# A change to a kernel

A Trainium2 kernel in raw Bass. Each change is traced through the code before it is run; then its result is given, and at the end why.

## The inputs

From the reference program:

~~~python
D_MODEL = 1024
BATCH = 1
SEQ = 256
DEPTH = 2
D_FF = 2816
GDN_HEADS = 8
GDN_DK = 128
GDN_DV = 128
GDN_CONV = 4
CHUNK = 64
CNV_CH = 1024
CNV_K = 31
W_Q = GDN_HEADS * GDN_DK
W_K = GDN_HEADS * GDN_DK
W_V = GDN_HEADS * GDN_DV
W_Z = GDN_HEADS * GDN_DV
W_BETA = GDN_HEADS
W_A = GDN_HEADS
W_GLU = 2 * CNV_CH
W_GATE = 2 * D_MODEL
SPLITS = [int(s) for s in np.cumsum([W_Q + W_K + W_V, W_Z, W_BETA, W_A, W_GLU])]
P_IN = W_Q + W_K + W_V + W_Z + W_BETA + W_A + W_GLU + W_GATE
RMS_EPS = 1e-6
LN_EPS = 1e-5
DEPTH_2 = 4
N_MIXERS = 3
N_GLA = (DEPTH_2 + 2) // 3
N_MLA = (DEPTH_2 + 1) // 3
N_CONV = DEPTH_2 // 3
ALPHA = (2 * DEPTH_2) ** 0.25
BETA = (8 * DEPTH_2) ** -0.25
PLE_DIM = 256
D_FF_2 = 4 * D_MODEL
MAX_OFFSET = 4096
GLA_HEADS = 4
GLA_DK = D_MODEL // 2 // GLA_HEADS
GLA_DV = D_MODEL // GLA_HEADS
GLA_GATE_RANK = 16
GLA_TAU = 16.0
GLA_HK = GLA_HEADS * GLA_DK
GLA_HV = GLA_HEADS * GLA_DV
GLA_IN = 2 * GLA_HK + GLA_HV + D_MODEL + GLA_GATE_RANK
MLA_V = 128
def setup_inputs(seed=0):
    out = dict(first_inputs(seed))
    for name, value in second_inputs(seed + 1).items():
        if name != "x":
            out[name + "_2"] = value
    return out
def setup_inputs(seed=0):
    import zlib
    import numpy as np
    out = dict(_drawn_inputs(seed))
    spreads = {}
    factors = {'ffn1_norm_pre': 3.005,
     'ffn1_norm_post': 4.3,
     'mix_norm_post': 3.378,
     'gdn_norm_w': 4.89,
     'cnv_pw1_b': 4.12,
     'cnv_ln_g': 4.02,
     'cnv_ln_b': 4.433,
     'cnv_b_o': 2.833,
     'ffn2_norm_pre': 5.16,
     'ffn2_norm_post': 7.564,
     'gla_b_gate_2': 8.0,
     'gla_norm_g_2': 8.0,
     'mla_q_norm_2': 8.0,
     'mla_kv_norm_2': 8.0}
    for name, (base, spread) in spreads.items():
        noise = np.random.default_rng([zlib.crc32(name.encode()), seed]).standard_normal(out[name].shape)
        drawn = base * np.exp(spread * noise) if base else spread * noise
        out[name] = __import__('jax').numpy.asarray(drawn.astype(out[name].dtype))
    for name, factor in factors.items():
        out[name] = (out[name] * factor).astype(out[name].dtype)
    return out
~~~

## The kernel

This version passes the check below. Parts that the changes do not touch are left out, as marked.

~~~python
from contextlib import ExitStack
import numpy as np
import concourse.bass as bass
from concourse import mybir
F32 = mybir.dt.float32
F32R = mybir.dt.float32r
I32 = mybir.dt.int32
ALU = mybir.AluOpType
ACT = mybir.ActivationFunctionType
AX = mybir.AxisListType
P = 128
D = 1024
SEQ = 256
NT = SEQ // P
KC = D // P
# ... lines 16 to 29 left out
LH, LDV = 4, 256
# ... lines 31 to 34 left out
KINDS = ["gla", "mla", "conv", "gla"]
# ... lines 36 to 38 left out
class Columns:
    def __init__(self):
        self.at, self.n, self.parts = {}, 0, []
    def add(self, name, key, count):
        self.at[key] = self.n
        self.parts.append((name, key, count))
# ... lines 45 to 155 left out
    slot, before, turn, after = [], [], [], []
# ... lines 157 to 178 left out
def stage_list():
    s, prev = [], "x_in"
    r = 0
    for i in range(L1):
        for part in ("ffn1", "mix", "ffn2"):
# ... lines 184 to 186 left out
            if part == "mix":
                s += [("z", tag), ("glu", tag, i), ("project16", tag), ("qkv", tag, i), ("mixer", tag, i),
                      ("gdn_out", tag, i, r), ("project", tag + ".cnv", 4, None),
                      ("blend", tag),
                      ("turn", tag + ".o", None), ("project", tag + ".out", 4, f"ffn2.{i}"),
# ... lines 192 to 197 left out
    for i, kind in enumerate(KINDS):
        tag, mlp, ple = f"{kind}.{i}", f"mlp.{i}", f"ple.{i}"
        then = f"{KINDS[i + 1]}.{i + 1}" if i + 1 < L2 else None
        s += [("begin", tag, prev, None), (kind, tag, i // 3), ("project", tag + ".out", 4, mlp), ("ln", tag, r, mlp),
              ("begin", mlp, tag, None), ("ffn", mlp, FF2_N, 4, None), ("ln", mlp, r + 1, ple),
              ("ple_product", ple), ("begin", ple, mlp, None), ("project", ple + ".g", 0, then), ("ple", ple, i, then)]
# ... lines 204 to 229 left out
        both = [group(t, g) for g in range(GROUPS)]
# ... lines 231 to 237 left out
def interleave(main, side, at):
# ... lines 239 to 241 left out
    for n, _ in enumerate(main):
# ... lines 243 to 257 left out
    def up(self, name, *keys, by=1):
        sem = self.sem(name)
        self.count[name] += by
        for key in keys:
            self.at[name, key] = self.count[name]
        return sem, by
    def reached(self, name, key):
        return self.sem(name), self.plan[name, key] if self.plan else 1
def emit(nc, io, plan, last=None):
# ... lines 267 to 273 left out
    with ctx:
        sg = Signals(nc, ctx, plan)
        up, when = sg.up, sg.reached
        def sb(name, shape, dt=F32, stack=ctx):
            return stack.enter_context(nc.sbuf_tensor(name, shape, dt))
# ... lines 279 to 281 left out
        w_lo = sb("w_lo_part", [P, NS_IN, UW], F32R)
        x = sb("x_res", [P, NT, D])
        xn = sb("xn", [P, NT, D])
        h_hi = sb("h_hi_part", [P, KC, SEQ], F32R)
        h_lo = sb("h_lo_part", [P, KC, SEQ], F32R)
# ... lines 287 to 325 left out
        c_hi = sb("conv_hi_part", [P, KC, SEQ], F32R, m1)
        c_lo = sb("conv_lo_part", [P, KC, SEQ], F32R, m1)
# ... lines 328 to 363 left out
        S = [lst[:, :, :], ld[:, :, :], tokens_last(la[:, :, :])]
        def level_of(n):
            return (n + 1) % 2
        gln = sb("gla_norm", [P, 1, LDV], F32, m2)
        m2.close()
        m3 = ExitStack()
        mw3 = ExitStack()
        mcn = sb("mcn", [P, NT, 512], F32, mw3)
        angle = sb("mla_angle", [P, SEQ], F32, mw3)
        posi = sb("posi", [P, SEQ], I32, mw3)
        turns = sb("mla_turns", [P, SEQ], F32, mw3)
        red = sb("mla_reduced", [P, SEQ], F32, mw3)
        mkr = sb("mkr", [P, SEQ], F32, mw3)
        mnorm = sb("mla_norm", [P, 1, 512], F32, mw3)
        mw3.close()
        msc = [sb("msc0", [P, MH, P], F32, m3), sb("msc1", [P, MH, SEQ], F32, m3)]
        mc3 = ExitStack()
        mc_hi = sb("mc_hi_part", [P, 4, SEQ], F32R, mc3)
        mc_lo = sb("mc_lo_part", [P, 4, SEQ], F32R, mc3)
        mc3.close()
        mpT = [sb("mpT0", [P, MH, 1, P], F32, m3), sb("mpT1", [P, MH, NT, P], F32, m3)]
        mkrT = sb("mkrT", [P, SEQ], F32, m3)
        mqnT = sb("mqnT", [P, MH, SEQ], F32, m3)
        mknT = sb("mknT", [P, MH, SEQ], F32, m3)
        mqrT = sb("mqrT", [P, MH, SEQ], F32, m3)
        mv = sb("mv", [P, NT, D], F32, m3)
        rope = sb("rope", [P, SEQ], F32, m3)
        invf = sb("invf", [P, 3], F32, m3)
        mrow = sb("mla_masked", [1, P + 4 * CH], F32, m3)
        mst = sb("mst", [P, 4, NT, MH], F32, m3)
        HEADS = [[[0, 2, 4, 6], [1, 3, 5, 7]], [[0, 2], [1, 3], [4, 6], [5, 7]]]
        SCORE_BANK = [[2, 3], [6, 7, 4, 5]]
        m3.close()
        m4 = ExitStack()
        cpad = sb("cpad", [P, KC, 2 + SEQ], F32, m4)
        sb("cpad_gap", [P, 112], F32, m4)
# ... lines 400 to 405 stand in the diff
        wx_raw = sb("wx_raw", [P, NS - NS_IN, UW], F32, wx)
        wx_hi = sb("wx_hi_part", [P, NS - NS_IN, UW], F32R, wx)
        wx_lo = sb("wx_lo_part", [P, NS - NS_IN, UW], F32R, wx)
        wx.close()
        def raw_of(s):
            return w_raw[:, s, :] if s < NS_IN else wx_raw[:, s - NS_IN, :]
        def hi_of(s):
            return w_hi[:, s, :] if s < NS_IN else wx_hi[:, s - NS_IN, :]
        def lo_of(s):
            return w_lo[:, s, :] if s < NS_IN else wx_lo[:, s - NS_IN, :]
        def unit_norm(u):
            kind, w, i, k = UNITS[u][:4]
            return [col((w[:4], i), k), col((w[:4], i), k + 1)] if kind == "G" and w.startswith("ffn") else None
        ps = ctx.enter_context(nc.psum_tensor("ps", [P, 8, BANK], F32))
        def acc(bank, t):
            return ps[:, bank + 2 * t:bank + 2 * t + 2, :].rearrange("p a b -> p (a b)")
        def heads_in(bank):
            return ps[:, bank, :].rearrange("p (h k) -> p h k", k=P)
        def pair(bank):
# ... lines 425 to 430 stand in the diff
            n = 2 * t + b if tag.startswith(("gla", "mix")) else 2 * (1 - t) + b
            return ps[:, n, :].rearrange("p (c s) -> p c s", s=P)
        def z_bank(t, b):
            return ps[:, 4 + b if t else 3 * b, :].rearrange("p (c s) -> p c s", s=P)
        def gdn_acc(t):
            return ps[:, 0:4:3, :] if t else ps[:, 1:3, :]
        def hid_bank(c, b):
            return ps[:, 2 * (c % 2) + b, :].rearrange("p (c s) -> p c s", s=SEQ)
        def col(key, n):
            at = COLS.at[key] + n
            return cols[:, at:at + 1]
        def wide(ap, n):
            return ap.rearrange("p (a b) -> p a b", b=1).to_broadcast([P, ap.shape[1], n])
        def slot_of(h):
            return (h % 2) * (MH // 2) + h // 2
        def over(ap, n):
            return ap.rearrange("p (a b) -> p a b", a=1).to_broadcast([P, n, ap.shape[1]])
        def by_chunk(ap):
            return ap.rearrange("p (a b) -> p a b", b=CH)
        block = ctx.enter_context(nc.Block())
        @block.sync
        def _(sp):
            def unit_in(u):
                s = SLOT[u]
                if BEFORE[u] is not None:
                    sp.wait_ge(sg.sem("w_lo"), BEFORE[u] + 1)
                    if s >= NS_IN and any(NARROW[BEFORE[u]:u]):
                        mix = f"mix.{sum(NARROW[n] and not NARROW[n + 1] for n in range(u)) - 1}"
                        sp.wait_ge(*when("y", (mix + ".y", NT - 1, GROUPS - 1)))
                sp.dma_start(raw_of(s), io["weights"][u]).then_inc(w_in[s], 16)
            sp.dma_start(x[:, 0, :], io["x"][:, 0]).then_inc(sg.sem("x_in0"), 16)
            sp.dma_start(const[:, C_ID, :], io["const"][:, C_ID]).then_inc(sg.sem("ident_in"), 16)
            sp.dma_start(cols[:, 0:KC], io["cols"][:, 0:KC]).then_inc(sg.sem("norm_in"), 16)
            unit_in(0)
            unit_in(1)
            sp.dma_start(x[:, 1, :], io["x"][:, 1]).then_inc(sg.sem("x_in1"), 16)
# ... lines 467 to 479 left out
        def _(pe):
# ... lines 481 to 486 left out
                pe.wait_ge(sg.sem("w_lo"), u + 1)
                return SLOT[u]
            def feature_chunk(s, out, hi, lo, k_n, first=0, ready=None):
                for k in range(k_n):
                    if ready:
                        pe.wait_ge(*when("h_lo", (ready, 1, k // 4)))
                    b = slice((first + k) * P, (first + k + 1) * P)
                    mm(out, hi_of(s)[:, b], hi[:, k, :], k == 0, False)
                    mm(out, hi_of(s)[:, b], lo[:, k, :], False, False)
                    last_ = mm(out, lo_of(s)[:, b], hi[:, k, :], False, k == k_n - 1)
                return last_
# ... lines 498 to 529 left out
                for c in range(4):
                    last_ = nc.tensor.transpose(turned_bank(t, b)[:, c, :], src[:, t, (4 * b + c) * P:(4 * b + c + 1) * P], ident)
                last_.then_inc(*up("turned", (tag, t, b)))
            def begin_tile(tag, t):
                begin_half(tag, t, 0)
                begin_half(tag, t, 1)
            def begin(tag, prev, key):
                if prev == "x_in":
                    begin_tile(tag, 0)
            def begin_at(nxt):
                if nxt is None or nxt.startswith("mix"):
                    return None
                return 2 if nxt.startswith("mlp") else 0
            def last_mm(tag, bank, slot, t, n, hi, lo, end):
                tok, c = slice(t * P, (t + 1) * P), slice(n * BANK, (n + 1) * BANK)
                out = ps[:, bank + 2 * t + n, :]
                mm(out, hi[:, tok], hi_of(slot)[:, c], False, False)
                mm(out, hi[:, tok], lo_of(slot)[:, c], False, False)
                return mm(out, lo[:, tok], hi_of(slot)[:, c], False, end)
            def last_units(tag, bank, parts, nxt):
                slots = []
                for t, n in ((t, n) for t in range(NT) for n in range(2)):
                    end = t == NT - 1 and n == 1
                    for j, (hi, lo, ready) in enumerate(parts):
                        if t == 0 and n == 0:
                            if ready:
                                pe.wait_ge(*when(*ready))
                            slots.append(next_unit())
                        if end and begin_at(nxt) is not None and 0 <= j - begin_at(nxt) < 2:
                            begin_half(nxt, 0, j - begin_at(nxt))
                        if end and tag.endswith(".cnv") and j in (1, 2):
                            turn_half(tag[:-4] + ".o", 0, j - 1)
                        last_ = last_mm(tag, bank, slots[j], t, n, hi, lo, j == LAST - 1)
                        if end:
                            last_.then_inc(*up("w_used", *([("product", tag)] if j == LAST - 1 else [])))
                    if not end:
# ... lines 566 to 576 stand in the diff
                    main, slots, first = tag[:-2], [], 4
                    for t in range(NT):
                        pe.wait_ge(*when("evacuated", (main, t)))
                        pe.wait_ge(*when("h_lo", (main, t, 0)))
                        for k in range(4):
                            if t == 0:
                                slots.append(next_unit())
                            if t == 0 and k == 3:
                                begin_tile(main, 1)
                            last_ = row_chunk(slots[k], out, h_hi[:, k, :], h_lo[:, k, :], 0, k == 0, False, tiles=[t])
                            if t == 1:
                                last_.then_inc(*up("w_used"))
                    pe.wait_ge(*when("h_lo", (main, 1, 1)))
                if tag.endswith(".out") and not tag.startswith("conv"):
                    slots, first = [], 4
                    if not ready.endswith(".o"):
                        turn_half(ready, 0, 0)
                        turn_half(ready, 0, 1)
                    def turn_second():
                        turn_half(ready, 1, 0)
                        turn_half(ready, 1, 1)
                    first_tile(slots, lambda n: out(0, n), (ready, 0, 0), turn_second)
                    pe.wait_ge(*when("h_lo", (ready, 1, 0)))
                    for k in range(4):
                        row_chunk(slots[k], out, h_hi[:, k, :], h_lo[:, k, :], 0, k == 0, False, tiles=[1]).then_inc(*up("w_used"))
                    for t in range(NT):
                        pe.wait_ge(*when("h_lo", (ready, t, 1)))
                    ready = None
                for k in range(first, KC - LAST):
                    if ready:
                        pe.wait_ge(*when(*lo_in(k)))
                    s = next_unit()
                    last_ = row_chunk(s, out, source[0][:, k, :], source[1][:, k, :], 0, k == 0, False)
                    last_.then_inc(*up("w_used"))
                last_units(tag, bank, [(source[0][:, k, :], source[1][:, k, :], lo_in(k)) for k in range(KC - LAST, KC)], nxt)
            def turn_half(tag, t, b):
# ... lines 613 to 622 left out
            def ffn(tag, n, blocks, nxt):
                def up_unit(s, c, j, t, high=True, low=True):
                    tok = slice(t * P, (t + 1) * P)
                    out = ps[:, 2 * (c % 2) + t, :]
                    for k in (2 * j, 2 * j + 1):
# ... lines 628 to 631 left out
                        if low:
                            last_ = mm(out, h_lo[:, k, tok], hi_of(s)[:, w], False, k == KC - 1)
                    return last_ if low else None
# ... lines 635 to 651 left out
                def gated_end():
# ... lines 653 to 674 left out
                    early = not nxt.startswith("mix")
                    if early:
                        begin_half(nxt, 0, 0)
                    piece(2, 1, 1).then_inc(*up("w_used"))
                    if early:
                        begin_half(nxt, 0, 1)
                    piece(3, 1, 1, True).then_inc(*up("w_used", ("product", tag)))
                    if not early:
                        begin_tile(nxt, 0)
                slots = []
                for j in range(4):
# ... lines 686 to 688 left out
                    up_unit(slots[j], 0, j, 0, low=False)
# ... lines 690 to 716 left out
                last_units(tag, 4, [(hid_hi[:, (n - 1) % 2, blk, :], hid_lo[:, (n - 1) % 2, blk, :], ("hid_lo", (tag, n - 1, blk // 2)))
                                    for blk in range(blocks)], nxt)
# ... lines 719 to 722 left out
            def qkv(tag, i):
                for c in range(24):
# ... lines 725 to 731 left out
                    last_ = feature_chunk(s, ps[:, c % 4, 0:SEQ], h_hi, h_lo, KC)
# ... lines 733 to 748 left out
                    row_chunk(slots[k], out, h_hi[:, k, :], h_lo[:, k, :], 0, k == 0, False, tiles=[1]).then_inc(*up("w_used"))
# ... lines 750 to 770 left out
            def glu_(tag, i):
                for c in range(KC):
# ... lines 773 to 775 left out
                    last_ = feature_chunk(s, ps[:, 4 + c % 4, 0:SEQ], h_hi, h_lo, KC)
                    last_.then_inc(*up("w_used"))
                    s = next_unit()
                    last_ = feature_chunk(s, ps[:, 4 + c % 4, SEQ:2 * SEQ], h_hi, h_lo, KC)
# ... lines 780 to 782 left out
            def heads(bank, f):
                for h in range(GROUP):
                    last_ = f(heads_in(bank)[:, h, :], h)
# ... lines 786 to 804 left out
            def conv_mean(tag, n):
                if n == 0:
                    pe.wait_ge(*when("evacuated", (tag + ".gb", 1)))
                for c in range(n * KC // 2, (n + 1) * KC // 2):
                    pe.wait_ge(*when("conv", (tag, c)))
# ... lines 810 to 941 left out
            def gla(tag, j):
                out = lambda t, n: ps[:, 2 * t + n, :]
                def chunk(c):
# ... lines 945 to 947 left out
                    feature_chunk(s, ps[:, 4 + c % 2, 0:SEQ], h_hi, h_lo, KC).then_inc(*up("w_used", ("lqk", tag, c)))
# ... lines 949 to 978 left out
                def outputs(t):
                    pe.wait_ge(*when("lscore", (tag, len(LEVELS), t)))
                    for h in range(LH):
                        bank, c = 4 + 2 * t + h // 2, slice((h % 2) * LDV, (h % 2 + 1) * LDV)
                        mm(ps[:, bank, c], lsc[:, t, h, :], lv[:, t, h * LDV:(h + 1) * LDV], h % 2 == 0, False)
                        for ci in (2 * t, 2 * t + 1):
                            r = slice((ci % 2) * CH, (ci % 2 + 1) * CH)
                            if ci:
                                last_ = mm(ps[r, bank, c], LQ[0][:, h, ci * CH:(ci + 1) * CH], S[ci - 1][:, h, :], False, True)
# ... lines 988 to 1058 left out
            def mla(tag, j):
# ... lines 1060 to 1080 left out
                def chunks(banks, first, key):
                    s = next_unit()
                    for c in range(4):
                        out = ps[:, banks[c // 2], (c % 2) * SEQ:(c % 2 + 1) * SEQ]
                        last_ = feature_chunk(s, out, mc_hi[:, first:first + 2], mc_lo[:, first:first + 2], 2, c * 2)
# ... lines 1086 to 1116 left out
                feature_chunk(s, ps[:, 6, 0:SEQ], h_hi, h_lo, KC).then_inc(*up("w_used", ("mkr", tag)))
# ... lines 1118 to 1166 left out
            def conv(tag, j):
                def up_unit(s, c, j, t, high=True, low=True):
                    tok = slice(t * P, (t + 1) * P)
                    out = ps[:, 2 * (c % 2) + t, :]
                    for k in (2 * j, 2 * j + 1):
# ... lines 1172 to 1175 left out
                        if low:
                            last_ = mm(out, h_lo[:, k, tok], hi_of(s)[:, w], False, k == KC - 1)
                    return last_ if low else None
                def turn_cu(c):
                    pe.wait_ge(*when("cu", (tag, c)))
                    for blk in range(2):
                        for t in range(NT):
                            last_ = nc.tensor.transpose(hid_bank(c, 0)[:, blk, t * P:(t + 1) * P],
                                                        cuh[:, c % 2, t, blk * P:(blk + 1) * P], ident)
                    last_.then_inc(*up("cu_turned", (tag, c)))
                slots = []
                for j in range(4):
                    if j % 2 == 0:
                        pe.wait_ge(*when("h_hi", (tag, 0, j // 2)))
                    slots.append(next_unit())
                    up_unit(slots[j], 0, j, 0, low=False)
                for j in range(4):
                    if j == 2:
                        begin_tile(tag, 1)
                    if j % 2 == 0:
                        pe.wait_ge(*when("h_lo", (tag, 0, j // 2)))
                    up_unit(slots[j], 0, j, 0, high=False)
                for j in range(4):
                    if j % 2 == 0:
                        pe.wait_ge(*when("h_lo", (tag, 1, j // 2)))
                    last_ = up_unit(slots[j], 0, j, 1)
                    last_.then_inc(*up("w_used", *([("up", tag, 0)] if j == 3 else [])))
                for c in range(1, KC // 2):
                    if c >= 2:
                        pe.wait_ge(*when("cu_in", (tag, c - 2)))
                    for j in range(4):
                        s = next_unit()
                        for t in range(NT):
                            last_ = up_unit(s, c, j, t)
                        last_.then_inc(*up("w_used", *([("up", tag, c)] if j == 3 else [])))
                        if j == 1:
                            turn_cu(c - 1)
# ... lines 1213 to 1220 stand in the diff
                pe.wait_ge(*when("ple_lo", tag))
                slots = []
                for t in range(NT):
                    for k in range(2):
                        if t == 0:
                            slots.append(next_unit())
                        last_ = row_chunk(slots[k], lambda t, n: ps[:, 2 * t + n, :], ple_hi[:, k, :], ple_lo[:, k, :],
                                          0, k == 0, k == 1, tiles=[t])
                        if t == 1:
                            last_.then_inc(*up("w_used", *([("product", tag)] if k == 1 else [])))
                    if t == 0:
                        last_.then_inc(*up("product", (tag, 0, 1)))
                        begin_tile(tag, 0)
            def ple(tag, i, then):
                pass
            def project_(tag, bank, nxt):
# ... lines 1237 to 1244 stand in the diff
            table = dict(begin=begin, turn=nothing, ffn=ffn, post=post, ln=ln, qkv=qkv, project=project_,
                         project16=project16, z=z, glu=glu_, mixer=mixer, gdn_out=gdn_out, blend=blend,
                         gla=gla, mla=mla, conv=conv, ple=ple, ple_product=ple_product)
            for name, *args in STAGES:
                table[name](*args)
            sg.at["units"] = used[0]
        @block.scalar
        def _(act):
            made, pos, owed = [0], [0], [0]
            A = nc.scalar.activation
            def weights(n, most=NU):
                pos[0] += n
                while made[0] < min(NU, most) and AFTER[made[0]] <= pos[0]:
                    u, s = made[0], SLOT[made[0]]
                    made[0] += 1
                    wd = unit_width(UNITS[u])
                    act.wait_ge(w_in[s], 16 * TURN[u])
                    if BEFORE[u] is not None:
                        act.wait_ge(sg.sem("w_used"), BEFORE[u] + 1)
                    scale = unit_norm(u)
                    if scale:
                        A(hi_of(s)[:, 0:BANK], raw_of(s)[:, 0:BANK], ACT.Copy, scale=scale[0])
                        A(hi_of(s)[:, BANK:], raw_of(s)[:, BANK:], ACT.Copy, scale=scale[1]).then_inc(*up("w_hi", u))
                    else:
                        A(hi_of(s)[:, 0:wd], raw_of(s)[:, 0:wd], ACT.Copy).then_inc(*up("w_hi", u))
            def ahead(n, last):
                for k in range(n - LAST if last else n):
                    weights(1)
                owed[0] = LAST if last else 0
            def turn(tag, key=None):
                take_half(tag, 0, 0)
                take_half(tag, 0, 1)
                owe(2)
                take_half(tag, 1, 0)
                take_half(tag, 1, 1)
                owe(owed[0])
# ... lines 1281 to 1320 left out
            def ffn(tag, n, blocks, nxt):
# ... lines 1322 to 1414 left out
            def project(tag, bank, nxt):
                if tag.endswith(".g"):
                    weights(4)
                    ahead(KC - 4, True)
                    return
                ahead(KC, True)
# ... lines 1421 to 1461 left out
            def gdn_out(tag, i, r):
# ... lines 1463 to 1476 left out
                for first in (0, KC // 2):
# ... lines 1478 to 1481 left out
                    for c in range(first, first + KC // 2):
                        act.wait_ge(*when("cnv_act", (tag, c)))
                        A(c_hi[:, c, :], hsq[:, c, :], ACT.Copy).then_inc(*up("h_hi", (tag + ".c", c)))
# ... lines 1485 to 1625 left out
            def mla(tag, j):
# ... lines 1627 to 1635 left out
                def copied(out, bank, what, n):
                    act.wait_ge(*when("w_used", (f"m{what}n", (tag, n))))
                    for b in range(2):
                        c = 4 * n + 2 * b
                        A(out[:, c:c + 2, :], ps[:, bank + b, :].rearrange("p (c s) -> p c s", s=SEQ), ACT.Copy).then_inc(*up("mT", (tag, what, n)))
# ... lines 1641 to 1656 left out
                A(rope[:, :], red[:, :], ACT.Sin).then_inc(*up("sine", tag))
                weights(2)
                copied(mqnT, 2, "q", 0)
                weights(1)
                copied(mqnT, 4, "q", 1)
                weights(1)
                copied(mknT, 6, "k", 0)
                weights(1)
                copied(mknT, 0, "k", 1)
                weights(1)
                act.wait_ge(*when("mv_first", tag))
                A(mv[:, 0, :], acc(2, 0), ACT.Copy).then_inc(*up("evacuated", (tag + ".v", 0)))
                act.wait_ge(*when("mkr_sum", tag))
                A(mkrT[:, :], ps[:, 0, 0:SEQ], ACT.Copy).then_inc(*up("mkr_out", tag))
                act.wait_ge(*when("w_used", ("product", tag + ".v")))
                A(mv[:, 1, :], acc(2, 1), ACT.Copy).then_inc(*up("evacuated", (tag + ".v", 1)))
                exps(0, 0)
                exps(0, 1)
                for g in range(4):
                    exps(1, g)
                weights(2)
                for t in range(NT):
                    take_half(tag + ".y", t, 0)
                    take_half(tag + ".y", t, 1)
            def conv(tag, j):
                def take_cu(c):
                    act.wait_ge(*when("cu_turned", (tag, c)))
                    A(cpad[:, 2 * c:2 * c + 2, 2:], hid_bank(c, 0), ACT.Copy).then_inc(*up("cu_in", (tag, c)))
                for c in range(KC // 2):
                    weights(2)
                    if c:
                        take_cu(c - 1)
                    weights(2)
                    act.wait_ge(*when("w_used", ("up", tag, c)))
                    if c >= 2:
                        act.wait_ge(*when("cu", (tag, c - 2)))
# ... lines 1693 to 1703 stand in the diff
                A(ple_y[:, 0, :], acc(0, 0), ACT.Copy).then_inc(*up("evacuated", (tag, 0)))
                take_tile(tag, 0, 1)
                owe(owed[0])
                product_wait(tag, 1)
                A(ple_y[:, 1, :], acc(0, 1), ACT.Copy).then_inc(*up("evacuated", (tag, 1)))
                weights(2)
                take_tile(tag, 1, 0)
                take_tile(tag, 1, 1)
            def ple(tag, i, then):
                def sigmoid(t, n):
                    product_wait(tag + ".g", t, n)
                    A(ple_g[:, t, n * BANK:(n + 1) * BANK], ps[:, 2 * t + n, :], ACT.Sigmoid).then_inc(*up("evacuated", (tag + ".g", t, n)))
                sigmoid(0, 0)
                sigmoid(0, 1)
                sigmoid(1, 0)
                if then:
                    take_tile(then, 0, 0)
                    take_tile(then, 0, 1)
                sigmoid(1, 1)
                if then:
                    owe(1)
                    take_tile(then, 1, 0)
                    take_tile(then, 1, 1)
                    owe(owed[0])
            table = dict(begin=begin, turn=turn, ffn=ffn, post=post, ln=ln, qkv=qkv, project=project,
                         project16=project16, z=z, glu=glu_, mixer=mixer, gdn_out=gdn_out, blend=nothing,
                         gla=gla, mla=mla, conv=conv, ple=ple, ple_product=ple_product)
            for name, *args in STAGES:
                table[name](*args)
            weights(0)
        @block.vector
        def _(dve):
            made, pos, owed, steps, taps = [0], [0], [0], [0], [None]
            V = nc.vector
            def link(ins):
                steps[0] += 1
                ins.then_inc(*up("v_step", steps[0]))
                dve.wait_ge(sg.sem("v_step"), steps[0])
            def weights(n, most=NU):
                pos[0] += n
                while made[0] < min(NU, most) and AFTER[made[0]] <= pos[0]:
                    u, s = made[0], SLOT[made[0]]
                    made[0] += 1
                    wd = unit_width(UNITS[u])
                    dve.wait_ge(*when("w_hi", u))
                    hi = hi_of(s).bitcast(F32)
                    scale = unit_norm(u)
                    if scale:
                        V.scalar_tensor_tensor(lo_of(s)[:, 0:BANK], raw_of(s)[:, 0:BANK], scale[0], hi[:, 0:BANK], ALU.mult, ALU.subtract)
                        V.scalar_tensor_tensor(lo_of(s)[:, BANK:], raw_of(s)[:, BANK:], scale[1], hi[:, BANK:], ALU.mult,
                                               ALU.subtract).then_inc(*up("w_lo", u))
                    else:
                        V.tensor_tensor(lo_of(s)[:, 0:wd], raw_of(s)[:, 0:wd], hi[:, 0:wd], ALU.subtract).then_inc(*up("w_lo", u))
# ... lines 1757 to 1760 left out
            def take_z(tag, t, b):
                dve.wait_ge(*when("h_hi", (tag + ".y", t, b)))
                at = (slice(None), slice(4 * b, 4 * b + 4), slice(t * P, (t + 1) * P))
                V.tensor_tensor(h_lo[at], z_bank(t, b), h_hi[at].bitcast(F32), ALU.subtract).then_inc(*up("h_lo", (tag + ".y", t, b)))
# ... lines 1765 to 1774 left out
            def take_tile(tag, t, b):
# ... lines 1776 to 1778 left out
                if not tag.startswith("mix"):
                    V.tensor_tensor(h_lo[:, 4 * b:4 * b + 4, tok], turned_bank(t, b),
                                    h_hi[:, 4 * b:4 * b + 4, tok].bitcast(F32), ALU.subtract).then_inc(*up("h_lo", (tag, t, b)))
                    return
                for c in range(4 * b, 4 * b + 4):
                    ins = V.scalar_tensor_tensor(h_lo[:, c, tok], turned_bank(t, b)[:, c % 4, :], col(key, c),
                                                 h_hi[:, c, tok].bitcast(F32), ALU.mult, ALU.subtract)
                ins.then_inc(*up("h_lo", (tag, t, b)))
            def take_half(tag, t, b):
                dve.wait_ge(*when("h_hi", (tag, t, b)))
                at = (slice(None), slice(4 * b, 4 * b + 4), slice(t * P, (t + 1) * P))
                V.tensor_tensor(h_lo[at], y_bank(tag, t, b), h_hi[at].bitcast(F32), ALU.subtract).then_inc(*up("h_lo", (tag, t, b)))
# ... lines 1791 to 1820 left out
            def ffn(tag, n, blocks, nxt):
                gated = blocks == 2
                def take_hidden(c):
                    for b in range(blocks // 2):
                        dve.wait_ge(*when("hid_hi", (tag, c, b)))
                        hi = hid_hi[:, c % 2, 2 * b:2 * b + 2, :].bitcast(F32)
                        V.tensor_tensor(hid_lo[:, c % 2, 2 * b:2 * b + 2, :], hid_bank(c, b), hi,
                                        ALU.subtract).then_inc(*up("hid_lo", (tag, c, b)))
                for c in range(n):
# ... lines 1830 to 1839 left out
                    elif c == 2:
                        ple_tag = tag.replace("mlp", "ple")
                        dve.wait_ge(*when("ple_hi", ple_tag))
                        V.tensor_tensor(ple_lo[:, :, :], ple_p[:, :, :], ple_hi[:, :, :].bitcast(F32),
                                        ALU.subtract).then_inc(*up("ple_lo", ple_tag))
# ... lines 1845 to 1946 left out
            def qkv(tag, i):
                link(V.memset(pre[:, :, 0:CONV1 - 1], 0.0))
                for c in range(24):
# ... lines 1950 to 1961 left out
                    if c == 9:
                        dve.wait_ge(*when("sums", tag))
                        link(V.tensor_copy(gate[:, 6:8, 0:32], ps[:, 6, 0:64].rearrange("p (t n) -> p t n", t=NT)))
                        V.tensor_tensor(gate[:, 6:8, 32:40], gate[:, 6:8, 8:16], gate[:, 6:8, 0:8],
                                        ALU.subtract).then_inc(*up("kdiff", tag))
# ... lines 1967 to 1971 left out
            def project(tag, bank, nxt):
                if tag.endswith(".g"):
                    weights(4)
                    ahead(KC - 4, True)
                    return
                ahead(KC, True)
# ... lines 1978 to 2014 left out
            def conv_taps(tag, i):
                for first in range(0, KC, 4):
                    dve.wait_ge(*when("glu", (tag, first + 3)))
                    for k in range(CONVB):
                        for c in range(first, first + 4):
# ... lines 2020 to 2023 left out
                            else:
                                dve.wait_ge(*when("conv", ("tap", tag, c, k - 1)))
                                ins = V.scalar_tensor_tensor(hc[:, c, :], glu[:, c, k:k + SEQ], w, hc[:, c, :],
                                                             ALU.mult, ALU.add)
                            ins.then_inc(*up("conv", ("tap", tag, c, k), *([(tag, c)] if k == CONVB - 1 else [])))
# ... lines 2029 to 2038 left out
            def gdn_out(tag, i, r):
                def channels(first):
                    for c in range(first, first + KC // 2):
                        dve.wait_ge(*when("h_hi", (tag + ".c", c)))
                        V.tensor_tensor(c_lo[:, c, :], hsq[:, c, :], c_hi[:, c, :].bitcast(F32),
                                        ALU.subtract).then_inc(*up("h_lo", (tag + ".c", c)))
# ... lines 2045 to 2051 left out
                for n in range(2):
                    half = slice(n * KC // 2, (n + 1) * KC // 2)
                    V.tensor_tensor(hc[:, half, :], hc[:, half, :], over(ps[:, 6, 0:SEQ], KC // 2),
                                    ALU.subtract).then_inc(*up("ln_center", (tag, n)))
# ... lines 2056 to 2088 left out
            def group(tag, t, g, step):
# ... lines 2090 to 2097 left out
                for h in range(GROUP):
                    ins = V.scalar_tensor_tensor(by_chunk(W[2][:, h, :]), by_chunk(heads_in(b0)[:, h, :]),
                                                 sums[:, g * GROUP + h:g * GROUP + h + 1], over(above[:, :], P // CH),
                                                 ALU.subtract, ALU.min)
# ... lines 2102 to 2182 left out
            def blend(tag):
                out = tag + ".o"
                def half(t, n):
                    c = slice(n * BANK, (n + 1) * BANK)
                    product_wait(tag + ".cnv", t, n)
# ... lines 2188 to 2199 left out
            def gla(tag, j):
                def distance(n):
# ... lines 2202 to 2206 left out
                    V.tensor_tensor(o, ref, L, ALU.subtract).then_inc(*up("ld", (tag, n)))
# ... lines 2208 to 2254 left out
                V.tensor_tensor(la[:, :, :], lb_[:, :, :], la[:, :, :], ALU.subtract).then_inc(*up("la", tag))
# ... lines 2256 to 2309 left out
            def mla(tag, j):
# ... lines 2311 to 2320 left out
                def take_c(t):
                    dve.wait_ge(*when("h_hi", (tag + ".c", t)))
                    tok = slice(t * P, (t + 1) * P)
                    V.tensor_tensor(mc_lo[:, :, tok], ps[:, t, :].rearrange("p (c s) -> p c s", s=P), mc_hi[:, :, tok].bitcast(F32),
                                    ALU.subtract).then_inc(*up("h_lo", (tag + ".c", t)))
                def roped(n, bank):
                    dve.wait_ge(*when("w_used", ("mqr", (tag, n))))
                    src = ps[:, bank:bank + 2, :].rearrange("p b (c s) -> p (b c) s", s=SEQ)
# ... lines 2329 to 2364 left out
                link(V.tensor_scalar(turns[:, :], turns[:, :], ROUND, None, ALU.subtract))
# ... lines 2366 to 2371 left out
                dve.wait_ge(*when("sine", tag))
                roped(0, 6)
                roped(1, 0)
                dve.wait_ge(*when("mkr_copy", tag))
                V.tensor_tensor(mkr[:, :], mkr[:, :], rope[:, :], ALU.mult).then_inc(*up("mkr_parts", tag))
                weights(2)
                weights(4)
                largest(0, 0)
                largest(0, 1)
                largest(1, 0)
                copied(0, 0)
                largest(1, 1)
                copied(0, 1)
                largest(1, 2)
                divided(0, 0)
                divided(0, 1)
                largest(1, 3)
                copied(1, 0)
                copied(1, 1)
                copied(1, 2)
                divided(1, 0)
                copied(1, 3)
                take_half(tag + ".y", 0, 0)
                take_half(tag + ".y", 0, 1)
                divided(1, 1)
                weights(2)
                take_half(tag + ".y", 1, 0)
                take_half(tag + ".y", 1, 1)
            def conv(tag, j):
                def taps_of(pair_):
                    for c in (2 * pair_, 2 * pair_ + 1):
                        for k in range(3):
                            w = col(("conv3", 0), c * 3 + k)
                            if k == 0:
                                dve.wait_ge(*when("cu_in", (tag, pair_)))
                                link(V.tensor_scalar(cz[:, c, :], cpad[:, c, 0:SEQ], w, None, ALU.mult))
# ... lines 2408 to 2413 stand in the diff
                    dve.wait_ge(*when("ctmp", (tag, c)))
                    V.tensor_tensor(cuh[:, c % 2, :, :], ctmp[:, c % 2, :, :], ps[:, 2 * (c % 2):2 * (c % 2) + 2, 256:512],
                                    ALU.mult).then_inc(*up("cu", (tag, c)))
                    if c:
                        taps_of(c - 1)
                weights(2)
# ... lines 2420 to 2431 stand in the diff
                owe(owed[0])
                weights(2)
                take_tile(tag, 1, 0)
                take_tile(tag, 1, 1)
            def ple(tag, i, then):
                def gated(t, n):
                    c = slice(n * BANK, (n + 1) * BANK)
                    dve.wait_ge(*when("evacuated", (tag + ".g", t, n)))
                    link(V.tensor_tensor(xn[:, t, c], ple_g[:, t, c], ple_y[:, t, c], ALU.mult))
                    keys = [("end", t)] if n else []
                    V.tensor_tensor(x[:, t, c], x[:, t, c], xn[:, t, c],
                                    ALU.add).then_inc(*up("x_new", (tag, t, n), *keys))
                gated(0, 0)
                gated(0, 1)
                gated(1, 0)
                if then:
                    take_tile(then, 0, 0)
                    take_tile(then, 0, 1)
                gated(1, 1)
                if then:
                    owe(1)
                    take_tile(then, 1, 0)
                    take_tile(then, 1, 1)
                    owe(owed[0])
            arrived(0)
            table = dict(begin=begin, turn=turn, ffn=ffn, post=post, ln=ln, qkv=qkv, project=project,
                         project16=project16, z=z, glu=glu_, mixer=mixer, gdn_out=gdn_out, blend=blend,
                         gla=gla, mla=mla, conv=conv, ple=ple, ple_product=ple_product)
            for name, *args in STAGES:
                table[name](*args)
            weights(0)
        @block.gpsimd
        def _(pool):
            loaded = [0]
            def rows_in(r):
                if r >= len(ROWS):
# ... lines 2468 to 2481 left out
                    pool.wait_ge(sg.sem("w_lo"), 2 * NS)
# ... lines 2483 to 2554 left out
def pack(inputs):
# ... lines 2556 to 2582 left out
    for name, (key, i), n in lay.parts:
# ... lines 2584 to 2627 left out
~~~

## The check

Each version is built for the chip and then run in the instruction-level simulator with its race detector on. The run must end, and the outputs must be finite and agree with the reference within bounds. A version can fail by a data race, a semaphore race, a deadlock, NaN or inf, wrong values, a read of memory that it has not written, or a refusal by the build. The simulator fills memory that was never written with NaN and refuses most reads of bytes that still belong to an earlier tile.

## Change 1, to the kernel above

~~~diff
--- before.py
+++ after.py
@@ -400,6 +400,9 @@
         cz = sb("cz", [P, KC, SEQ], F32, m4)
         ctmp = sb("ctmp", [P, 2, NT, 256], F32, m4)
         cuh = sb("conv_cu", [P, 2, NT, 256], F32, m4)
+        sb("cy_gap", [P, 3968], F32, m4)
+        cy_hi = sb("cy_hi_part", [P, KC, SEQ], F32R, m4)
+        cy_lo = sb("cy_lo_part", [P, KC, SEQ], F32R, m4)
         m4.close()
         wx = ExitStack()
         sb("below", [P, (W_TOP - 3 * 3 * UW * 4 - W_BASE) // 4], F32, wx)
@@ -425,6 +428,8 @@
             return ps[:, bank:bank + 2, :].rearrange("p a (b c) -> p (a b) c", c=P)
         w_in = [sg.sem(f"w_in{n}") for n in range(NS)]
         PREV = {tag: (prev, key) for name, tag, prev, key in (x for x in STAGES if x[0] == "begin")}
+        def gate_bank(c):
+            return ps[:, (0, 1, 3, 2)[c % 4], 0:SEQ]
         def turned_bank(t, b):
             return ps[:, 4 + 2 * t + b, :].rearrange("p (c s) -> p c s", s=P)
         def y_bank(tag, t, b):
@@ -566,11 +571,9 @@
                         last_.then_inc(*up("product", (tag, t, n)))
                 if nxt and begin_at(nxt) is None:
                     begin_tile(nxt, 0)
-            def project(tag, bank, nxt, source=(h_hi, h_lo), ready=None, more=None):
+            def project(tag, bank, nxt, source=(h_hi, h_lo), ready=None):
                 def lo_in(k):
                     return ("h_lo", (ready, k | 1)) if ready else None
-                if more:
-                    pe.wait_ge(*when(*more))
                 first = 0
                 out = lambda t, n: ps[:, bank + 2 * t + n, :]
                 if tag.endswith(".g"):
@@ -1213,8 +1216,12 @@
                 for c in range(KC):
                     if c >= 4:
                         pe.wait_ge(*when("cbz", (tag, c - 4)))
+                    if c == 0:
+                        pe.wait_ge(*when("cu_in", (tag, KC // 2 - 2)))
+                    if c == 3:
+                        pe.wait_ge(*when("cu_in", (tag, KC // 2 - 1)))
                     s = next_unit()
-                    feature_chunk(s, ps[:, 4 + c % 4, 0:SEQ], h_hi, h_lo, KC).then_inc(*up("w_used", ("cb", tag, c)))
+                    feature_chunk(s, gate_bank(c), h_hi, h_lo, KC).then_inc(*up("w_used", ("cb", tag, c)))
                     if c == 1:
                         turn_cu(KC // 2 - 1)
             def ple_product(tag):
@@ -1237,8 +1244,10 @@
                 main = tag.rsplit(".", 1)[0]
                 ready = {"out": main + (".o" if main.startswith("mix") else ".y"),
                          "cnv": main + ".c"}.get(tag.rsplit(".", 1)[1])
-                more = ("cbz", (main, KC - 1)) if main.startswith("conv") else None
-                project(tag, bank, nxt, (c_hi, c_lo) if tag.endswith("cnv") else (h_hi, h_lo), ready, more)
+                parts = (c_hi, c_lo) if tag.endswith("cnv") else (h_hi, h_lo)
+                if main.startswith("conv") and tag.endswith(".out"):
+                    parts = (cy_hi, cy_lo)
+                project(tag, bank, nxt, parts, ready)
             def nothing(*args):
                 pass
             pe.wait_ge(sg.sem("ident_in"), 16)
@@ -1693,11 +1702,11 @@
                     A(ctmp[:, c % 2, :, :], ps[:, 2 * (c % 2):2 * (c % 2) + 2, 0:256], ACT.Copy).then_inc(*up("ctmp", (tag, c)))
                 weights(2)
                 take_cu(KC // 2 - 1)
-                weights(KC - 2)
-                act.wait_ge(*when("w_used", ("cb", tag, KC - 1)))
                 for c in range(KC):
+                    if c < KC - 2:
+                        weights(1)
                     act.wait_ge(*when("cbz", (tag, c)))
-                    A(h_hi[:, c, :], cz[:, c, :], ACT.Copy).then_inc(*up("h_hi", (tag + ".y", c)))
+                    A(cy_hi[:, c, :], cz[:, c, :], ACT.Copy).then_inc(*up("h_hi", (tag + ".y", c)))
             def ple_product(tag):
                 take_tile(tag, 0, 0)
                 product_wait(tag, 0)
@@ -2408,6 +2417,9 @@
                             else:
                                 link(V.scalar_tensor_tensor(cz[:, c, :], cpad[:, c, k:k + SEQ], w, cz[:, c, :],
                                                             ALU.mult, ALU.add))
+                def low(c):
+                    dve.wait_ge(*when("h_hi", (tag + ".y", c)))
+                    V.tensor_tensor(cy_lo[:, c, :], cz[:, c, :], cy_hi[:, c, :].bitcast(F32), ALU.subtract).then_inc(*up("h_lo", (tag + ".y", c)))
                 link(V.memset(cpad[:, :, 0:2], 0.0))
                 for c in range(KC // 2):
                     weights(4)
@@ -2420,12 +2432,12 @@
                 taps_of(KC // 2 - 1)
                 for c in range(KC):
                     dve.wait_ge(*when("w_used", ("cb", tag, c)))
-                    V.tensor_tensor(cz[:, c, :], cz[:, c, :], ps[:, 4 + c % 4, 0:SEQ], ALU.mult).then_inc(*up("cbz", (tag, c)))
+                    V.tensor_tensor(cz[:, c, :], cz[:, c, :], gate_bank(c), ALU.mult).then_inc(*up("cbz", (tag, c)))
                     if c < KC - 2:
                         weights(1)
-                for c in range(KC):
-                    dve.wait_ge(*when("h_hi", (tag + ".y", c)))
-                    V.tensor_tensor(h_lo[:, c, :], cz[:, c, :], h_hi[:, c, :].bitcast(F32), ALU.subtract).then_inc(*up("h_lo", (tag + ".y", c)))
+                    if c:
+                        low(c - 1)
+                low(KC - 1)
             def ple_product(tag):
                 take_tile(tag, 0, 0)
                 take_tile(tag, 0, 1)
~~~

### Trace

1. The hunks in order.
 - Allocation: a gap `sb("cy_gap", [P, 3968])`, then `cy_hi` and `cy_lo` [P, KC, SEQ] F32R, in stack m4 after `cuh`.
 - `gate_bank(c)`: PSUM banks 0, 1, 3, 2 by c%4, columns 0:256.
 - PE `project`: the `more` parameter and its wait go.
 - PE `conv`: gates move from banks 4..7 to 0..3, with waits on `cu_in` of chunk 2 (at c=0) and chunk 3 (at c=3).
 - PE `project_`: conv `.out` reads `cy_hi`, `cy_lo`; the wait on `cbz` of KC-1 goes.
 - ACT `conv`: `weights(KC - 2)` is spread over the loop, the wait on `cb` of KC-1 goes, and the copy goes to `cy_hi`.
 - DVE `conv`: a new `low(c)` writes `cy_lo` one trip behind the multiply, which now reads `gate_bank(c)`.

2. Space: do the new tensors reach live bytes? Offsets from the start of m4: `cpad` 8*258*4 = 8256, gap 448 (8704), `cz` 8192 (16896), `ctmp` 4096 (20992), `cuh` 4096 (25088), `cy_gap` 15872 (40960), `cy_hi` to 49152, `cy_lo` to 57344. m3, opened after `m2.close()` and closed before m4, with MH = 8 (as the four-by-two head lists and D = 8*128 imply), holds 4096+8192+4096+8192+1024+3*8192+8192+1024 = 59392 bytes up to the end of `rope`, and more after. Both stacks begin at the same place, so m4 stays below the top of m3. No space refusal follows.

3. Could `cy_lo` run into the `wx_*` slots, which sit above `below`? W_TOP and W_BASE stand in left-out lines. The `mla` stage uses m3 up to beyond 59392. The guard in `unit_in`, naming `mix.{...}` from NARROW transitions, ties the restricted spans to the mix stages, so the wide slots are presumably in use during `mla` too. `cy_lo` ends lower than m3, which makes an overlap unlikely, though NARROW itself is not printed.

4. What did the bytes 40960..57344 hold before? In m3 terms: `mknT` 33792..41984, `mqrT` ..50176, `mv` ..58368. Their readers are PE matmuls of mla.1. Between lie its out project, ln, mlp.1 and ple.1. ACT writes `cy_hi` only after `cbz`, itself after `cb`, and the Trainium skill's TensorE page states that matmuls complete in program order. Hence those reads of mla.1 are finished. Whether a Pool load for gla.3 lands early in this range is in left-out lines; nothing printed shows one.

5. PSUM, gate c=0 in bank 0. Earlier users: up chunk 2 (`2 * (c % 2) + t`: banks 0 and 1), the `ctmp` read of chunk 2, the `cu` read, then `turn_cu(2)` into `hid_bank(2, 0)`, bank 0, read by `take_cu(2)`. The new `when("cu_in", (tag, KC // 2 - 2))` names chunk 2, and ACT increments it on that read. Bank 0 is free.

6. Gate c=1 in bank 1: its last readers are `ctmp` and `cu` of chunk 2. `cu_in` of 2 follows `cu_turned` of 2, which follows `cu` of 2, which follows `ctmp` of 2. The wait at c=0 covers bank 1 as well.

7. Gate c=2 in bank 3: last written by up chunk 3, t=1, then read by ACT (`ctmp` 3) and DVE (`cu` 3). No new wait at c=2. Does anything order it? After c=1 PE runs `turn_cu(KC // 2 - 1)`, whose first line is `pe.wait_ge(*when("cu", (tag, c)))` with c=3. That is before gate 2 on the same queue, so bank 3 is free. The swapped order 3, 2 in `gate_bank` matters here: bank 2 then holds the turned chunk 3 being read by `take_cu(3)` while PE writes bank 3, a different bank.

8. Gate c=3 in bank 2: waits on `cu_in` of 3, the read of that bank. Gates 4..7 reuse banks 0, 1, 3, 2 and wait on `cbz` of c-4, the DVE read of the same bank. The concurrent pairs (PE on one bank, DVE on another) are always on different banks, which the PSUM page of the Trainium skill allows.

9. Project without its `more` wait. `("project", tag + ".out", 4, mlp)` writes banks 4+2t+n, 4..7. Earlier the gates lived there; now the last users are `turned_bank(t, b)` of the begin transposes. Their readers are ACT and DVE; PE in `conv` waits on `h_lo` of tiles 0 and 1, both halves, before the rest of chunk 0, and DVE reads after `h_hi`. Banks 4..7 are free. The next ffn's use of 0..3 is behind the project, whose wait on `h_lo` of key 7 comes after `cbz` 7.

10. Operand readiness. `lo_in(k)` waits on `("h_lo", ("conv.2.y", k | 1))`. `low(c)` increments `h_lo` with `(tag + ".y", c)`: same key, ascending. For k=0 the wait is for c=1, covering chunks 0 and 1; for k=7, c=7. `low(c)` waits on `h_hi` of c, so `cy_hi` is written too. The tag "conv.2.out" skips the special `.out` branch, and the last units take `source[0]`, now `cy_hi`. No read precedes its write.

11. Overwriting the gates' input: ACT formerly waited for `cb` 7 because it overwrote `h_hi`, which the gates read. It now writes `cy_hi`, so the removed wait has nothing left to protect. The later writer of `h_hi`, the mlp begin, follows PE transposes issued after all gates.

12. Same-engine and cross-engine order on `cz`: DVE multiplies in place, ACT reads after `cbz` c, and `low(c)` reads after `h_hi` c, which implies `cbz` c completed. The taps end in `link`, so the multiply sees finished values.

13. Deadlock: ACT trip c does `weights(1)`, then waits on `cbz` c. DVE trip c waits on `cb` c, issues `cbz` c, does `weights(1)` (needing ACT's `w_hi`), then `low(c-1)`. Positions: 16 up units plus 2, then 19 at c=0, 24 at c=5; units of `conv` total 24. AFTER is left out; at worst position 19+c asks for units through gate c+2 to be used. c=0: gate 2 needs only `cu` 3. c=1: gate 3 needs `cu_in` 3, which ACT gave earlier. c=3: gate 5 needs `cbz` 1, which DVE issued two trips before. c=5: gate 7 needs `cbz` 3. `low(c-1)` needs ACT trip c-1, whose waits are `cbz` c-1 and weights that DVE already matched. Trips 6 and 7 have no weights. No cycle appears.

14. PE's wait at c=0 on `cu_in` 2: `turn_cu(2)` is issued in up chunk 3 at j=1, and ACT reaches `take_cu(2)` after `ctmp` 2 and two weights. At c=3, `turn_cu(3)` precedes on PE. Neither waits on something later.

15. Legality: DVE `low` reads SBUF only and writes F32R, as `c_lo` does in `gdn_out`; the multiply has one PSUM input, within the one-input limit on the PSUM page of the Trainium skill. Shapes are [P, 256] throughout.

16. Weighing: no fault was found. The riskiest access is gate 2 into bank 3, closed by the `cu` wait in `turn_cu(3)`; the remaining risk is placement against left-out allocations. The forecast is that the version passes.

Verdict before the run: it passes the check (chance of passing: 86 in 100).

### Result

The version passed the check. It also gave the right result on a Trainium2 chip.

## Why change 1 passed

A near version failed with a data race:

~~~text
PsumBankConflict: PSUM bank conflict (core 0): PE WRITE(ps) and the earlier Activation READ(ps) both use PSUM bank 0, partitions 0-31, and nothing orders them: the earlier instruction is Activation instruction #1833 and engine PE is only synchronized with Activation instructions through #1830.
Prior Instruction I-21664 : ACT Activation wait:S[cu_turned]>=3 out=[dt.float32@cpad_set+1034:[[2064, 128], [258, 2], [1, 256]]] in=[dt.float32@ps_set:[[4096, 128], [1, 512]], 0, 1, 0] func=ActivationFunctionType.Copy  update:S[cu_in]++1
[cut]
~~~

From that version to this one:

~~~diff
--- before.py
+++ after.py
@@ -401,4 +401,5 @@
         ctmp = sb("ctmp", [P, 2, NT, 256], F32, m4)
         cuh = sb("conv_cu", [P, 2, NT, 256], F32, m4)
+        sb("cy_gap", [P, 3968], F32, m4)
         cy_hi = sb("cy_hi_part", [P, KC, SEQ], F32R, m4)
         cy_lo = sb("cy_lo_part", [P, KC, SEQ], F32R, m4)
@@ -1216,4 +1217,6 @@
                     if c >= 4:
                         pe.wait_ge(*when("cbz", (tag, c - 4)))
+                    if c == 0:
+                        pe.wait_ge(*when("cu_in", (tag, KC // 2 - 2)))
                     if c == 3:
                         pe.wait_ge(*when("cu_in", (tag, KC // 2 - 1)))
~~~

The change could most easily have broken at gate 0. `gate_bank(0)` is bank 0, and `take_cu(2)` reads that bank through `hid_bank(2, 0)`. In the old code the gates used `4 + c % 4`, banks 4 to 7, which kept them clear of it. Now `pe.wait_ge(*when("cu_in", (tag, KC // 2 - 2)))` at `c == 0` holds PE until that read has completed.

The near version lacks this line. Its message names a PE write and an Activation read of bank 0. The read waits for `cu_turned` of 3 and writes `cpad_set+1034`; 1034 = 4*258 + 2, so it is `take_cu(2)`. PE's other waits there are on `cu_in` of chunk 1 (up chunk 3), on `cu` of chunk 2 and on `w_lo` of its units; none names `cu_in` of chunk 2, and the message has PE synchronized only through #1830, before #1833. The message as printed does not name the PE instruction, but the write is gate 0: it is PE's only write to bank 0 between `turn_cu(2)` and the wait on `cu_in` at `c == 3`, which orders all later ones.

The rule is in the message and on the PSUM page: two engines on one bank and quadrant need an order. Bank 1 is covered by the same wait, bank 3 by `turn_cu(3)` waiting on `cu`, bank 2 by the wait at `c == 3`, and reuse by `cbz`. The near version also lacks `cy_gap`; its message concerns PSUM only, and no run shown here removes the gap alone.

The trace in hindsight. Step 5 decided it: it named chunk 2 in bank 0, its reader `take_cu(2)` and the wait at c=0, the place where the near version failed. Steps 6 to 8 closed the other three banks. Step 16 ranked gate 2 into bank 3 as riskiest; the run that failed points to bank 0, which step 5 had already closed. Recounts agree: `cy_lo` ends at 57344, `rope` at 59392, and weight positions run from 19 to 24. Steps 3, 4 and 13 rested on left-out lines (W_TOP and NARROW, Pool loads, AFTER); the pass settles those doubts for this build.

To carry over. When matmul outputs move to PSUM banks that another engine evacuates, list the last reader of each new bank and find what orders the first matmul there after that reader's completion.
